# A change to a kernel

A Trainium2 kernel in raw Bass. Each change is traced through the code before it is run; then its result is given, and at the end why.

## The inputs

From the reference program:

~~~python
D_MODEL = 1024
BATCH = 1
SEQ = 1024
DEPTH = 1
DEC_BATCH = 1
DEC_SEQ = 32
PAST_LEN = 256
CHUNK = 64
D_SSM = D_MODEL // 2
SSM_GROUP_DIM = 16
SSM_GROUPS = D_SSM // SSM_GROUP_DIM
SSM_STATE = 64
D_POOL = D_MODEL // 2
POOL_WINDOWS = (2, 4, 8, 16)
POOL_GROUPS = len(POOL_WINDOWS)
POOL_GROUP_DIM = D_POOL // POOL_GROUPS
POOL_OUT_DIM = D_MODEL // POOL_GROUPS
POOL_MAXW = max(POOL_WINDOWS)
POOL_HIST = POOL_MAXW - 1
D_FF = 2816
D_IN_PROJ = D_SSM + D_POOL + 2 * D_MODEL
EPS = 1e-6
DT_MIN = 1e-3
DT_MAX = 1e-1
kernel_name = "gated_s5_pool_macaron_stream_step"
~~~

The reference program's inputs, by name, type and shape:

~~~text
x_prompt: float32 [1, 1024, 1024]
x_sample: float32 [1, 32, 1024]
state_ssm_re: float32 [1, 1, 32, 64]
state_ssm_im: float32 [1, 1, 32, 64]
cache_pool: float32 [1, 1, 15, 512]
ffn1_pre_g: float32 [1, 1024]
ffn1_w_in: float32 [1, 1024, 5632]
ffn1_w_out: float32 [1, 2816, 1024]
ffn1_post_g: float32 [1, 1024]
mix_pre_g: float32 [1, 1024]
w_in: float32 [1, 1024, 3072]
b_in: float32 [1, 3072]
ssm_lambda_re: float32 [1, 32, 64]
ssm_lambda_im: float32 [1, 32, 64]
ssm_log_step: float32 [1, 32]
ssm_b_re: float32 [1, 32, 64, 16]
ssm_b_im: float32 [1, 32, 64, 16]
ssm_c_re: float32 [1, 32, 16, 64]
ssm_c_im: float32 [1, 32, 16, 64]
ssm_d: float32 [1, 512]
ssm_w_glu: float32 [1, 512, 2048]
ssm_b_glu: float32 [1, 2048]
pool_w: float32 [1, 4, 128, 256]
pool_scale: float32 [1, 1024]
w_out: float32 [1, 1024, 1024]
mix_post_g: float32 [1, 1024]
ffn2_pre_g: float32 [1, 1024]
ffn2_w_in: float32 [1, 1024, 5632]
ffn2_w_out: float32 [1, 2816, 1024]
ffn2_post_g: float32 [1, 1024]
~~~

## The kernel

This version passes the check below. Parts that the changes do not touch are left out, as marked.

~~~python
from contextlib import ExitStack
from math import pi, sqrt
import numpy as np
import concourse.bass as bass
from concourse import mybir
F32 = mybir.dt.float32
F32R = mybir.dt.float32r
I32 = mybir.dt.int32
ACT = mybir.ActivationFunctionType
ALU = mybir.AluOpType
ds = bass.ds
P = 128
D = 1024
DT = D // P
# ... lines 15 to 17 left out
L = 8
KP, KS = SEQ // L, DEC // L
K = KP + KS
T = L * K
NB = 3
BW = T // NB
G, GC, NS = 32, 16, 64
NPAIR = G // 2
DS = 512
# ... lines 27 to 30 left out
V_PRE1, V_POST1, V_PREM, V_POSTM, V_PRE2, V_POST2, V_PSC, V_BIN, V_BGLU, V_D = 0, 8, 16, 24, 32, 40, 48, 56, 80, 96
# ... lines 32 to 36 left out
def of(f, x):
    if not isinstance(x, Along):
        return f(x)
    v = [f(x.a * k + x.b) for k in range(x.n)]
    step = v[1] - v[0]
    assert all(q - p == step for p, q in zip(v, v[1:])), v
    return v[0] if step == 0 else x.i * step + v[0]
class Plan:
    def __init__(self):
        self.unit, self.block, self.last = {}, {}, []
        self.n = 0
    def add(self, key, units, blocks_of_unit, together=False):
# ... lines 49 to 73 left out
UNITS = len(plan.last)
def layer(nc, a, outs):
    (y_prompt, y_sample, re_prompt, im_prompt, pool_prompt, re_sample, im_sample, pool_sample) = outs
    ctx = ExitStack()
    with ctx:
        def sb(name, shape, dt=F32, on=ctx):
            return on.enter_context(nc.sbuf_tensor(name, shape, dt))
        def sem(name):
            return ctx.enter_context(nc.semaphore(name))
        def scratch(name, shape):
            return nc.dram_tensor(name, shape, F32, kind="Internal").ap()
        h_dram = scratch("h_dram", (P, DT, T))
        u_dram = scratch("u_dram", (4, P, T))
# ... lines 87 to 94 stand in the diff
        rstd = sb("rstd", [P, T])
        ident = sb("ident", [P, P])
        ones = sb("ones", [P, P])
        vecs = sb("vecs", [P, P])
        ta = sb("ta", [P, 2, BW])
        tb = sb("tb", [P, 2, BW])
        std = sb("std", [P, BW])
        rpost = sb("rpost", [P, BW])
        sq = sb("sq", [P, 2, BW])
        ssum = sb("ssum", [P, 2, BW])
# ... lines 105 to 109 left out
        y_hi, y_lo, pl_hi, pl_lo = z_hi[:, 0:4], z_lo[:, 0:4], z_hi[:, 4:8], z_lo[:, 4:8]
# ... lines 111 to 121 left out
        with ExitStack() as s:
# ... lines 123 to 133 left out
            wlo = sb("wlo", [P, 2, NPAIR, 16], F32, s)
            whi = sb("whi", [P, 2, NPAIR, 8], F32, s)
            ctmp = sb("ctmp", [P, 2, NPAIR * GC], F32, s)
# ... lines 137 to 147 left out
            taps = sb("taps", [P, 2 * P], F32, s)
# ... lines 149 to 152 left out
            dst_ = sb("dst_", [P, 8], F32, s)
            bst = sb("bst", [P, 6], F32, s)
# ... lines 155 to 157 left out
            r4 = sb("r4", [P, 2, K], F32, s)
            vr = sb("vr", [P, 2, K], F32, s)
            vi = sb("vi", [P, 2, K], F32, s)
# ... lines 161 to 168 stand in the diff
            tail = sb("tail", [P, 4, 2, 16], F32, s)
        mt = [ta[:, 0, :], ta[:, 1, :], tb[:, 0, :]]
        og = [tb[:, 1, :], std[:, :], rpost[:, :]]
        prow = mtmp[0:16].rearrange("p a b c -> p (a b c)")[:, 0:2 * DS].rearrange("p (w d) -> p w d", w=2)
        bank = [ctx.enter_context(nc.psum_tensor(f"bank{i}", [P, 512], F32)) for i in range(8)]
        PA, PB, PC = bank[0:3], bank[3:6], bank[6:8]
        w_loaded = [sem(f"w_loaded{i}") for i in range(RAW_SLOTS)]
        glu_value_loaded = sem("glu_value_loaded")
        w_hi_done, w_ready, pe_block = sem("w_hi_done"), sem("w_ready"), sem("pe_block")
        const_ready, vec_loaded = sem("const_ready"), sem("vec_loaded")
        vec_mm, vec_ready = sem("vec_mm"), sem("vec_ready")
        x_loaded = [sem(f"x_loaded{i}") for i in range(9)]
        x_turned, x_dve, x_act = sem("x_turned"), sem("x_dve"), sem("x_act")
        sq_done, sum_done, stat_done, std_done, recip_done = (sem(n) for n in ("sq_done", "sum_done", "stat_done", "std_done", "recip_done"))
        zhi_done, z_ready, h_done, t_done = sem("zhi_done"), sem("z_ready"), sem("h_done"), sem("t_done")
        acc_zero, acc_done = sem("acc_zero"), sem("acc_done")
        in_free, ta_done, silu_done, h_mul, hid_hi_done, hid_ready, out_free = (
            {f: sem(f"{n}{f}") for f in (1, 2, 3)} for n in ("in_free", "ta_done", "silu_done", "h_mul", "hid_hi_done", "hid_ready", "out_free"))
        h_spilled, h_back = sem("h_spilled"), sem("h_back")
        own = {n: sem(f"{n}_step") for n in ("dve_prep", "dve_mix", "dve_pool", "act_prep", "pool_prep")}
        sp_loaded, sp_mm, sp_ev = sem("sp_loaded"), sem("sp_mm"), sem("sp_ev")
        prep_act, prep_dve = sem("prep_act"), sem("prep_dve")
        m_scaled, m_out = sem("m_scaled"), sem("m_out")
# ... lines 192 to 200 stand in the diff
        pool_free, gp_done = sem("pool_free"), sem("gp_done")
        side_loaded = [sem(f"side_loaded{i}") for i in range(2)]
        sig_m, merge_a, merge_t, merge_read = sem("sig_m"), sem("merge_a"), sem("merge_t"), sem("merge_read")
        dcol_done, y_turned, yrow_ready = sem("dcol_done"), sem("y_turned"), sem("yrow_ready")
        y_out = [sem(f"y_out{i}") for i in range(4)]
        state_out = sem("state_out")
        block = ctx.enter_context(nc.Block())
        cols = lambda b: slice(b * BW, (b + 1) * BW)
        def unit_source(key, g, q):
            if isinstance(key, tuple) and key[0] in (1, 2):
                f, what = key
                if what == "in":
                    c = of(lambda x: (2 * x + q // 2) * P + (q % 2) * DFF, g)
# ... lines 214 to 224 left out
        def load_unit(sp, key, g, q):
            name = key if isinstance(key, tuple) else (key,)
            u_of = lambda x: plan.unit[(*name, x) if key != "pool" else "pool"] + q
            slot = of(lambda x: u_of(x) % RAW_SLOTS, g)
            if isinstance(g, Along) or u_of(g) >= RAW_SLOTS:
                sp.wait_ge(w_ready, of(lambda x: u_of(x) - RAW_SLOTS + 1, g))
            src, form = unit_source(key, g, q)
            dst = w_raw[:, slot, :]
            if form == "k":
                dst = dst.rearrange("p (k n) -> p k n", k=DT)
            elif form == "g":
                dst = dst.rearrange("p (g o) -> p g o", g=4)
            elif form == "kh":
                dst = dst.rearrange("p (k h n) -> p k h n", k=4, h=2)
                sp.dma_start(dst[:, :, 0, :], src[:, :, 0, :]).then_inc(glu_value_loaded, 16)
                sp.wait_ge(glu_value_loaded, 16 * (2 * g + q + 1))
                sp.dma_start(dst[:, :, 1, :], src[:, :, 1, :]).then_inc(w_loaded[slot], 16)
                return
            sp.dma_start(dst, src).then_inc(w_loaded[slot], 16)
        def loaded_value(u):
            return 16 * (u // RAW_SLOTS + 1)
        def split_hi(act, u):
            slot = of(lambda x: x % RAW_SLOTS, u)
            out = of(lambda x: x % SPLIT_SLOTS, u)
            act.wait_ge(w_loaded[slot], of(loaded_value, u))
            if isinstance(u, Along) or u >= SPLIT_SLOTS:
                act.wait_ge(pe_block, of(lambda x: plan.last[x - SPLIT_SLOTS], u))
            nc.scalar.activation(w_hi[:, out, :], w_raw[:, slot, :], ACT.Copy).then_inc(w_hi_done, 1)
        def split_lo(dve, u):
            slot = of(lambda x: x % RAW_SLOTS, u)
            out = of(lambda x: x % SPLIT_SLOTS, u)
            dve.wait_ge(w_hi_done, of(lambda x: x + 1, u))
            nc.vector.tensor_tensor(w_lo[:, out, :], w_raw[:, slot, :], w_hi[:, out, :].bitcast(F32),
                                    ALU.subtract).then_inc(w_ready, 1)
# ... lines 259 to 267 left out
        def square(act, J, m, src):
# ... lines 269 to 271 left out
            nc.scalar.activation(sq[:, m % 2, :], src, ACT.Square).then_inc(sq_done, 1)
        def add_squares(pool, J):
            for m in range(1, DT):
# ... lines 275 to 279 left out
                nc.gpsimd.tensor_tensor(ssum[:, J % 2, :], sq[:, 0, :] if m == 1 else ssum[:, J % 2, :],
                                        sq[:, m % 2, :], ALU.add).then_inc(sum_done, 1)
        def stat(pe, J, out, free=None):
# ... lines 283 to 285 left out
            nc.tensor.matmul(out[:, 0:BW], ones[:, :], ssum[:, J % 2, :], start=True, stop=True).then_inc(stat_done, 1)
        def root(act, J, src):
# ... lines 288 to 290 left out
            nc.scalar.activation(std[:, :], src[:, 0:BW], ACT.Sqrt, bias=epsc[:, 0:1], scale=1.0 / D).then_inc(std_done, 1)
        def recip(dve, J, dst):
            dve.wait_ge(std_done, J + 1)
            nc.vector.reciprocal(dst, std[:, :]).then_inc(recip_done, 1)
        STAT_H = [PC[0], PC[1], PC[0]]
        def z_hi_part(act, stage, b, m, gain):
            if stage:
                act.wait_ge(h_done, 24 * (stage - 1) + 8 * b + m + 1)
            nc.scalar.activation(z_hi[:, m, cols(b)], xres[:, m, cols(b)], ACT.Copy,
                                 scale=vecs[:, gain + m:gain + m + 1]).then_inc(zhi_done, 1)
        def z_lo_part(dve, stage, b, m, gain):
            dve.wait_ge(zhi_done, 24 * stage + 8 * b + m + 1)
            nc.vector.scalar_tensor_tensor(z_lo[:, m, cols(b)], xres[:, m, cols(b)], vecs[:, gain + m:gain + m + 1],
                                           z_hi[:, m, cols(b)].bitcast(F32), ALU.mult, ALU.subtract).then_inc(z_ready, 1)
# ... lines 305 to 313 left out
        def residual_step(dve, stage, b, what, m):
# ... lines 315 to 319 left out
            nc.vector.scalar_tensor_tensor(ta[:, slot, :], acc[:, m, cols(b)], vecs[:, g:g + 1], rpost[:, :],
# ... lines 321 to 325 left out
            nc.vector.scalar_tensor_tensor(xres[:, m, cols(b)], ta[:, slot, :], 0.5 if stage != 2 else 1.0,
                                           xres[:, m, cols(b)], ALU.mult, ALU.add).then_inc(h_done, 1)
        def out_key(ph, g):
# ... lines 329 to 334 stand in the diff
            hs = of(lambda x: 2 * (x % 2), g)
            pe.wait_ge(w_ready, u + 2)
# ... lines 337 to 355 stand in the diff
            return {1: 1, 3: 2, 2: 3}[ph]
        def pe_last(pe, ph):
            st = stage_of(ph)
            def after(b):
                if b == 1:
                    stat(pe, job(st, "acc", 0), PA[0])
                if b == 2:
                    stat(pe, job(st, "acc", 1), PA[1])
                    stat(pe, job(st, "acc", 2), PA[2])
            pe_out(pe, ph, last_group(ph), after)
        def dve_last(dve, ph, next_units):
# ... lines 367 to 380 stand in the diff
                residual_step(dve, st, 0, *s)
            for b in (1, 2):
                recip(dve, job(st, "acc", b), rpost[:, :])
                if b == 2:
                    for u in next_units:
                        split_lo(dve, u)
# ... lines 387 to 389 left out
        def act_last(act, ph, next_units):
            st, g = stage_of(ph), last_group(ph)
            def sqa(b, m):
                act.wait_ge(out_free[ph], 24 * g + 8 * b + m + 1 + 26)
# ... lines 394 to 436 left out
        def pe_in(pe, f, g, hooks=None):
            z_all = 24 * (1 if f == 1 else 3)
            for q in range(4):
# ... lines 440 to 442 left out
                for b in range(NB):
                    out = (PA, PB)[q % 2][b][:, 0:BW]
                    if q % 2 == 0:
                        pe.wait_ge(in_free[f], of(lambda x: 3 * (2 * x + q // 2) + b + 1, g))
# ... lines 447 to 471 left out
        def dve_ffn_in(dve, f, g, before=None):
            for j, b, n in tile_blocks(g):
# ... lines 474 to 478 left out
                dve.wait_ge(pe_block, of(lambda x: plan.block[(f, "in", x)] + 6 * j + 3 + b + 1, g))
                s = (3 * j + b) % 2
                nc.vector.tensor_tensor(ta[:, s, :], PA[b][:, 0:BW], rstd[:, cols(b)], ALU.mult).then_inc(ta_done[f], 1)
                nc.vector.tensor_tensor(tb[:, s, :], PB[b][:, 0:BW], rstd[:, cols(b)], ALU.mult).then_inc(in_free[f], 1)
                dve.wait_ge(silu_done[f], n + 1)
                dve.wait_ge(in_free[f], n + 1 + 3)
# ... lines 485 to 487 left out
                nc.vector.tensor_tensor(hid_lo[:, hs, cols(b)], tb[:, s, :], hid_hi[:, hs, cols(b)].bitcast(F32),
                                        ALU.subtract).then_inc(hid_ready[f], 1)
# ... lines 490 to 494 left out
        def act_ffn_in(act, f, g, first=False, before=None):
            for j, b, n in tile_blocks(g):
# ... lines 497 to 505 left out
                if not first and j == 0 and b == 0:
                    act.wait_ge(pe_block, of(lambda x: plan.block[(f, "out", x - 2)] + 24, g))
                hs = of(lambda x: 2 * (x % 2) + j, g)
                nc.scalar.activation(hid_hi[:, hs, cols(b)], tb[:, s, :], ACT.Copy).then_inc(hid_hi_done[f], 1)
# ... lines 510 to 523 left out
        def dve_ffn(dve, f, before, next_units):
            if f == 2:
                dve.sem_inc(in_free[f], 3)
# ... lines 527 to 529 left out
            dve.sem_inc(out_free[f], 26)
# ... lines 531 to 554 left out
        def sp_ffn(sp, f, skip=0):
# ... lines 556 to 573 left out
        def vec_rows(sp):
# ... lines 575 to 580 left out
            for t in range(L):
                sp.dma_start(vrow[V_D:V_D + G, t * GC:(t + 1) * GC],
                             a["ssm_d"].rearrange("(g c) -> g c", c=GC)).then_inc(vec_loaded, 16)
# ... lines 584 to 598 left out
        def pe_start(pe):
            pe.wait_ge(const_ready, 5)
            pe.wait_ge(vec_loaded, VEC_DMAS)
            nc.tensor.transpose(PC[0][:, 0:P], vrow[:, :], ident[:, :]).then_inc(vec_mm, 1)
            F = 0
# ... lines 604 to 615 left out
        def empty_x(eng, copy, which, done):
            F = 0
            for tile in ORDER:
                for half in range(2):
                    if F % 2 == which:
                        eng.wait_ge(x_turned, F + 1)
                        src = bank[F % 6][:, :].rearrange("p (j t) -> p j t", j=4)
                        dst = xres[:, 4 * half:4 * half + 4, :]
                        if tile < 8:
                            copy(dst[:, :, tile * K:tile * K + KP], src[:, :, 0:P]).then_inc(done, 1)
# ... lines 626 to 662 left out
        class Steps:
            def __init__(self, eng, s, i=None, per=0, base=0):
                self.eng, self.s, self.i, self.per, self.base, self.n = eng, s, i, per, base, 0
            def do(self, ins):
                self.n += 1
                ins.then_inc(self.s, 1)
            def sync(self):
                if self.base + self.n > 0 or self.i is not None:
                    v = self.base + self.n
                    self.eng.wait_ge(self.s, v if self.i is None else self.i * self.per + v)
        def take(dst, src):
            return nc.vector.tensor_scalar(dst, src, 1.0, None, ALU.mult)
        def cmul(st, out, x, y, tmp, conj_x=False, neg_im=False):
# ... lines 676 to 703 left out
        def dve_prep_a(dve):
# ... lines 705 to 721 left out
            st.sync(); st.do(ts(v("t0"), v("th"), 1 / (2 * pi), MAGIC, ALU.mult, ALU.add))
            st.sync(); st.do(ts(v("n"), v("t0"), MAGIC, None, ALU.subtract))
            x = v("th")
            for c in (6.28125, 0.00193500518798828125, 3.0199159819567e-7):
                st.sync(); st.do(stt(v("r"), v("n"), -c, x, ALU.mult, ALU.add))
                x = v("r")
            st.sync(); st.do(ts(v("r"), v("r"), -3.1415925, 3.1415925, ALU.max, ALU.min))
# ... lines 729 to 734 stand in the diff
            nc.scalar.activation(v("sh"), v("r"), ACT.Sin, scale=0.5).then_inc(prep_act, 1)
        def dve_prep_b(dve, st):
            ts, stt, tt, cp = nc.vector.tensor_scalar, nc.vector.scalar_tensor_tensor, nc.vector.tensor_tensor, nc.vector.tensor_copy
            dve.wait_ge(prep_act, 2)
            st.do(tt(v("t0"), v("sh"), v("sh"), ALU.mult))
            st.sync(); st.do(ts(v("cs"), v("t0"), -2.0, 1.0, ALU.mult, ALU.add))
# ... lines 741 to 744 left out
            st.do(tt(v("t0"), lr, lr, ALU.mult))
            st.do(tt(v("t1"), li, li, ALU.mult))
# ... lines 747 to 762 left out
            def powers(tab, lo, n, by):
                st.sync()
                t = [ctmp[:, c, 0:NPAIR * n].rearrange("p (j k) -> p j k", k=n) for c in range(2)]
                cmul(st, [tab[:, c, :, by + 1 if lo else by + 1:by + 1 + n] for c in range(2)],
                     [tab[:, c, :, lo:lo + n] for c in range(2)],
                     [tab[:, c, :, by:by + 1].broadcast_to([P, NPAIR, n]) for c in range(2)], t)
# ... lines 769 to 775 left out
            x = ("cs", "sn")
            for y in (("w2r", "w2i"), ("w4r", "w4i"), ("w8r", "w8i")):
# ... lines 778 to 783 stand in the diff
                x = y
            st.sync()
            for c, n in enumerate(("w8r", "w8i")):
                st.do(cp(wlo[:, c, :, 0:1], v(n).unsqueeze(2)))
                st.do(nc.vector.memset(whi[:, c, :, 0:1], 1.0 - c))
                st.do(tt(v(("rhr", "rhi")[c]), v("m8"), sp_[:, (H0R, H0I)[c]:(H0R, H0I)[c] + 16], ALU.mult))
            def spread(tab, lo, n, by):
                st.sync()
                t = [ctmp[:, c, 0:NPAIR * n].rearrange("p (j k) -> p j k", k=n) for c in range(2)]
                cmul(st, [tab[:, c, :, by + 1:by + 1 + n] for c in range(2)],
                     [tab[:, c, :, lo:lo + n] for c in range(2)],
# ... lines 795 to 808 stand in the diff
            v0 = plan.block[("mix", 0)]
            return i * 18 + (v0 + 3 * q + b + 1)
        def pe_mix(pe):
# ... lines 812 to 814 left out
            with pe.Fori(0, 4) as i:
                for q in range(6):
                    pe.wait_ge(w_ready, i * 6 + (plan.unit[("mix", 0)] + q + 1))
                    slot = (plan.unit[("mix", 0)] + q) % SPLIT_SLOTS
                    for b in range(NB):
                        pe.wait_ge(m_scaled, i * 18 + (3 * q + b + 1))
                        for k in range(DT):
# ... lines 822 to 828 stand in the diff
                    if q in (3, 5):
                        pe_y(pe, i, q // 2 - 1)
        def pe_tables(pe, i):
            pe.wait_ge(pq_ready, i + 1)
            pe.wait_ge(e_read, i * 2 + 1)
            for c in range(2):
                for p in range(4):
                    mm = nc.tensor.transpose(PB[c][:, p * P:(p + 1) * P], pt[:, c, p].rearrange("p s c -> p (s c)"), ident[:, :])
                mm.then_inc(prep_mm, 1)
            for p in range(4):
                for c in range(2):
                    mm = nc.tensor.matmul(PB[2][32 * p:32 * p + 32, 0:P], bbst[:, c, p].rearrange("p g c -> p (g c)"),
                                          qt[:, c, p, 0:L, :].rearrange("p k c -> p (k c)"), start=(c == 0), stop=(c == 1))
            mm.then_inc(prep_mm, 1)
        def pe_states(pe, i, hf):
            if hf == 0:
                pe.wait_ge(prep_ev, i * 3 + 3)
                pe.wait_ge(ur_loaded, (i + 1) * 128)
            else:
                pe.wait_ge(e_read, i * 2 + 2)
# ... lines 849 to 854 left out
            mm.then_inc(e_mm, 1)
        def pe_y(pe, i, hf):
            if hf == 0:
                pe.wait_ge(toep_loaded, (i + 1) * 128)
            pe.wait_ge(hb_ready, i * 2 + (hf + 1))
            pe.wait_ge(y_ev, i * 2 + (hf + 1))
# ... lines 861 to 870 left out
            mm.then_inc(y_mm, 1)
        DVE_PER = 82
        def dve_mix(dve):
            tt, stt, cp = nc.vector.tensor_tensor, nc.vector.scalar_tensor_tensor, nc.vector.tensor_copy
            dve.wait_ge(h_spilled, 48)
            dve.sem_inc(m_scaled, 3)
            dve.sem_inc(e_read, 1)
            dve.sem_inc(y_ev, 1)
# ... lines 879 to 882 left out
            with dve.Fori(0, 4) as i:
                st = Steps(dve, own["dve_mix"], i, DVE_PER, 2)
                st.sync()
                pairs = lambda tab, c: tab[:, c, ds(i * 4, 4)]
                def evac(q):
                    for b in range(NB):
                        dve.wait_ge(pe_block, mix_block(i, q, b))
                        dve.wait_ge(m_out, i * 18 + (3 * q + b + 1))
                        tt(mt[b], PA[b][:, 0:BW], rstd[:, cols(b)], ALU.mult).then_inc(m_scaled, 1)
                split_lo(dve, mix_unit(i, 2))
                dve.wait_ge(y_mm, i * 2 + 1)
                shp = lambda k: [P, 4, k, GC]
                tmp = lambda k: [mtmp[:, c, :, 0:k * GC].rearrange("p j (k c) -> p j k c", c=GC) for c in range(2)]
# ... lines 896 to 901 stand in the diff
                for c in range(2):
                    st.do(nc.vector.memset(bbst[:, c], 0.0))
                st.do(take(dst_[:, :], vecs[:, ds(i * 8 + V_D, 8)]))
                st.do(take(bst[:, 0:1], vecs[:, ds(i * 1 + V_BIN, 1)]))
                st.do(take(bst[:, 1:2], vecs[:, ds(i * 1 + (V_BIN + 4), 1)]))
                st.do(take(bst[:, 2:6], vecs[:, ds(i * 4 + (V_BIN + 8), 4)]))
                st.sync()
                for c in range(2):
                    for h in range(2):
                        rows = slice(64 * h, 64 * h + 64)
# ... lines 912 to 924 stand in the diff
                cmul(st, wtv, [pairs(whi, c).unsqueeze(3).broadcast_to(w4) for c in range(2)],
                     [pairs(wlo, c).unsqueeze(2).broadcast_to(w4) for c in range(2)], tw)
                st.sync()
                st.do(cp(wt[:, :, :, KP:K], wt[:, :, :, 0:KS]))
# ... lines 929 to 936 stand in the diff
                evac(3)
                split_lo(dve, mix_unit(i, 6))
                dve_y(dve, st, i, 0)
                evac(4)
                split_lo(dve, mix_unit(i, 7))
                dve_states(dve, st, i, 1)
                evac(5)
                dve_y(dve, st, i, 1)
                assert st.n == DVE_PER, st.n
        def dve_states(dve, st, i, hf):
            tt, stt, cp = nc.vector.tensor_tensor, nc.vector.scalar_tensor_tensor, nc.vector.tensor_copy
            dve.wait_ge(e_mm, i * 2 + (hf + 1))
# ... lines 949 to 953 left out
            tt(r4[:, :, :], E[0], w[1], ALU.mult).then_inc(e_read, 1)
            dve.wait_ge(e_read, i * 2 + (hf + 2))
# ... lines 956 to 963 left out
            flat = lambda x: x.rearrange("p q k -> p (q k)")
            dd = flat(dec[:, 2 * hf:2 * hf + 2, :])
            st.do(nc.vector.tensor_tensor_scan(flat(r1[:, :, :]), dd, flat(vr[:, :, :]), 0.0, ALU.mult, ALU.add))
            st.do(nc.vector.tensor_tensor_scan(flat(r2[:, :, :]), dd, flat(vi[:, :, :]), 0.0, ALU.mult, ALU.add))
# ... lines 968 to 970 left out
            for c in range(2):
                st.do(take(hfin[:, c, ds(i * 4 + 2 * hf, 2)].unsqueeze(2), hb[:, c, :, KP:KP + 1]))
                st.do(take(hfin[:, 2 + c, ds(i * 4 + 2 * hf, 2)].unsqueeze(2), hb[:, c, :, K:K + 1]))
            st.sync()
            for c in range(2):
                st.do(take(hb[:, c, :, KP:KP + 1], sp_[:, ds(i * 4 + (2 * hf + (H0R, H0I)[c]), 2)].unsqueeze(2)))
            st.sync()
            dve.sem_inc(hb_ready, 1)
# ... lines 979 to 984 stand in the diff
                ins = stt(yv[:, j, :], ur[:, g, :], dst_[:, g:g + 1], PC[h][:, qq * K:(qq + 1) * K], ALU.mult, ALU.add)
                if j < 3:
                    st.do(ins)
            ins.then_inc(y_ev, 1)
            dve.wait_ge(y_ev, i * 2 + (hf + 2))
            st.sync()
            st.do(tt(ya[:, :, :], yv[:, :, :], yv[:, :, :], ALU.mult))
            st.sync()
            st.do(nc.vector.tensor_scalar(ya[:, :, :], ya[:, :, :], 0.044715, 1.0, ALU.mult, ALU.add))
            st.sync()
# ... lines 995 to 1008 stand in the diff
                        act.wait_ge(m_scaled, i * 18 + (3 * q + b + 1 + 3))
                        fn = ACT.Sigmoid if q > 1 else ACT.Identity
                        if q == 1:
                            nc.scalar.activation(up[:, ds(i * T + b * BW, BW)], mt[b], fn, bias=bst[:, 1:2]).then_inc(m_out, 1)
                            continue
                        n = (0, None, 1, 2, 3, 4)[q]
                        act.wait_ge(m_stored[b], i * 80 + 16 * (n + 1))
                        nc.scalar.activation(og[b], mt[b], fn, bias=bst[:, q:q + 1]).then_inc(m_out, 1)
                    for b in range(NB):
                        if q == 1:
                            continue
                        act.wait_ge(m_out, i * 18 + (3 * q + b + 1 + 3))
                        if q == 0:
                            act.dma_start(u_dram[ds(i, 1), :, cols(b)].rearrange("o p t -> p (o t)"), og[b]).then_inc(m_stored[b], 16)
                        else:
                            act.dma_start(gate_dram[ds(i * 4 + q - 2, 1), :, cols(b)].rearrange("o p t -> p (o t)"),
                                          og[b]).then_inc(m_stored[b], 16)
# ... lines 1026 to 1040 stand in the diff
                    evac(q)
                    if q in (3, 4):
                        split_hi(act, mix_unit(i, q + 3))
                    if q in (3, 5):
# ... lines 1045 to 1053 stand in the diff
                sp.wait_ge(y_ev, i * 2 + 1)
                for s in range(L):
# ... lines 1056 to 1061 stand in the diff
                                 taps_dram.rearrange("(g c) x -> c g x", c=GC)[:, :, P - GC * s:2 * P - GC * s]).then_inc(toep_loaded, 16)
            for q in range(3, 6):
                load_unit(sp, "mix", 0, q)
            with sp.Fori(0, 3) as j:
                load_unit(sp, "mix", Along(j, 3, 1, 1), 0)
# ... lines 1067 to 1073 stand in the diff
            tt, cp, ts = nc.gpsimd.tensor_tensor, nc.gpsimd.tensor_copy, nc.gpsimd.tensor_scalar
            for g in range(4):
                w = 2 << g
# ... lines 1077 to 1087 left out
                src, dst = ext, sum_a
                for level in range(g + 1):
# ... lines 1090 to 1095 left out
                    src, dst = dst, src
# ... lines 1097 to 1104 left out
                pool.sem_inc(pooled, 1)
        MIX_END = plan.block["pool"]
        def pe_after(pe):
            pe.wait_ge(tail_ready, 1)
            nc.tensor.transpose(PB[0][0:64, 0:P], hfin[:, :, :].rearrange("p a j -> p (a j)"), ident[:, :])
            for w in range(2):
                for g in range(4):
                    mm = nc.tensor.transpose(PB[1 + w][0:16, g * P:(g + 1) * P], tail[:, g, w, :], ident[:, :])
            mm.then_inc(last_mm, 1)
            pe.wait_ge(pl_ready, 4)
            u = plan.unit["pool"]
            pe.wait_ge(w_ready, u + 1)
            for m in range(DT):
                for b in range(NB):
                    n = NB * m + b
                    if n >= 2:
                        pe.wait_ge(gp_done, n - 1)
                    three(PC[n % 2][:, 0:BW], wslices(u % SPLIT_SLOTS, m * P, m * P + P),
# ... lines 1123 to 1134 stand in the diff
                if m >= 2:
                    dve.wait_ge(gp_stored[m % 2], 16 * (m // 2))
                for b in range(NB):
                    n = NB * m + b
                    dve.wait_ge(pe_block, MIX_END + n + 1)
                    nc.vector.scalar_tensor_tensor(gp_out[:, m % 2, cols(b)], PC[n % 2][:, 0:BW], vecs[:, V_PSC + m:V_PSC + m + 1],
                                                   gp_in[:, m % 2, cols(b)], ALU.mult, ALU.mult).then_inc(gp_done, 1)
        def act_after(act):
            act.wait_ge(pe_block, MIX_END)
# ... lines 1144 to 1149 stand in the diff
                nc.scalar.activation(prow[:, w, :], PB[1 + w][0:16, :], ACT.Copy).then_inc(last_ev, 1)
            split_hi(act, plan.unit["pool"] + 2)
            act.wait_ge(last_ev, 3)
            for n, out in enumerate((re_prompt, im_prompt, re_sample, im_sample)):
                act.dma_start(out.rearrange("(j g) s -> j (g s)", g=2), hfrow[16 * n:16 * n + 16, :]).then_inc(state_out, 16)
            for w, out in enumerate((pool_prompt, pool_sample)):
# ... lines 1156 to 1168 stand in the diff
            for m in range(DT + 1):
                if m < DT:
                    if m >= 2:
# ... lines 1172 to 1176 left out
            sp.wait_ge(pl_ready, 4)
# ... lines 1178 to 1192 left out
        def pe_glu(pe, g):
            for q in range(2):
                u = plan.unit[("glu", g)] + q
                m = 2 * g + q
                pe.wait_ge(w_ready, u + 1)
                for b in range(NB):
                    pe.wait_ge(in_free[3], 3 * m + b + 1)
                    for h, out in ((0, PA), (1, PB)):
                        for k in range(4):
                            c0 = (2 * k + h) * P
                            mm = three(out[b][:, 0:BW], wslices(u % SPLIT_SLOTS, c0, c0 + P),
# ... lines 1204 to 1210 stand in the diff
                pe_glu(pe, g)
                pe_out(pe, 3, g - 1)
            pe_last(pe, 3)
        def dve_glu(dve, g):
            stt, tt = nc.vector.scalar_tensor_tensor, nc.vector.tensor_tensor
            for q in range(2):
                m = 2 * g + q
                split_lo(dve, plan.unit[("glu", g)] + q + 2)
                for b in range(NB):
# ... lines 1220 to 1223 left out
                    stt(ta[:, s, :], PA[b][:, 0:BW], vecs[:, V_BGLU + m:V_BGLU + m + 1], tb[:, s, :], ALU.add, ALU.mult).then_inc(in_free[3], 1)
                    dve.wait_ge(in_free[3], n + 1 + 3)
# ... lines 1226 to 1228 left out
                    tt(tb[:, s, :], ta[:, s, :], pr, ALU.add).then_inc(h_mul[3], 1)
                    dve.wait_ge(hid_hi_done[3], n + 1)
                    hs = m % 4
                    tt(hid_lo[:, hs, cols(b)], tb[:, s, :], hid_hi[:, hs, cols(b)].bitcast(F32), ALU.subtract).then_inc(hid_ready[3], 1)
        def act_glu(act, g):
            for q in range(2):
                m = 2 * g + q
                split_hi(act, plan.unit[("glu", g)] + q + 2)
                for b in range(NB):
                    n = NB * m + b
                    s = n % 2
                    act.wait_ge(pe_block, plan.block[("glu", g)] + 3 * q + b + 1)
                    if n >= 2:
                        act.wait_ge(hid_ready[3], n - 1)
                    nc.scalar.activation(tb[:, s, :], PB[b][:, 0:BW], ACT.Sigmoid,
                                         bias=vecs[:, V_BGLU + 8 + m:V_BGLU + 9 + m]).then_inc(sig_m, 1)
# ... lines 1245 to 1252 left out
                    nc.scalar.activation(hid_hi[:, hs, cols(b)], tb[:, s, :], ACT.Copy).then_inc(hid_hi_done[3], 1)
        def dve_merge(dve, next_units):
            dve.wait_ge(acc_zero, 2)
            dve.sem_inc(in_free[3], 3)
            dve.sem_inc(out_free[3], 26)
# ... lines 1258 to 1282 left out
        def pe_end(pe):
            F = 0
            for tile in TILES:
# ... lines 1286 to 1289 left out
                for half in range(2):
# ... lines 1291 to 1293 left out
                    for j in range(4):
                        m = 4 * half + j
                        src = xres[:, m, :]
                        if tile == 8:
                            src = dcol[:, m, :]
                        else:
                            src = src[:, tile * K:tile * K + KP]
# ... lines 1301 to 1303 left out
        def act_end(act):
            F = 0
            for tile in TILES:
                rows = DEC if tile == 8 else P
                for half in range(2):
# ... lines 1309 to 1311 left out
                    nc.scalar.activation(yrow[0:rows, tile % 4, 512 * half:512 * half + 512], PB[F % 3][0:rows, :],
                                         ACT.Copy).then_inc(yrow_ready, 1)
# ... lines 1314 to 1342 left out
        def _(pool):
# ... lines 1344 to 1355 left out
            pool.wait_ge(pl_ready, 4)
# ... lines 1357 to 1385 left out
        def _(dve):
            dve.wait_ge(vec_mm, 1)
            nc.vector.tensor_copy(vecs[:, :], PC[0][:, 0:P]).then_inc(vec_ready, 1)
# ... lines 1389 to 1394 left out
            dve.sem_inc(in_free[1], 3)
# ... lines 1396 to 1398 left out
            before = lambda st: (lambda b: recip_row(dve, st, b))
# ... lines 1400 to 1413 left out
        def _(pe):
            pe_start(pe)
            pe_ffn(pe, 1)
            pe.sem_inc(y_mm, 1)
# ... lines 1418 to 1456 left out
~~~

## The check

Each version is built for the chip and then run in the instruction-level simulator with its race detector on. The run must end, and the outputs must be finite and agree with the reference within bounds. A version can fail by a data race, a semaphore race, a deadlock, NaN or inf, wrong values, a read of memory that it has not written, or a refusal by the build. The simulator fills memory that was never written with NaN and refuses most reads of bytes that still belong to an earlier tile. The race detector takes semaphore waits and drains, with what follows from them, as order. Queue order serves between TensorE's matmuls and transposes, except in the row-tile case below; on another engine it does not order a compute instruction's write after an earlier compute instruction's read, whatever the distance. It also counts as data races, when nothing orders them, two engines on one PSUM bank and 32-partition quadrant, reads included; two matmuls from different row tiles of one tiling mode into one bank and quadrant; and two Pool instructions in which different Q7 cores both read or both write the same 16 partitions, the cores being counted from each operand's start partition. A wait on an engine's compute instruction covers its earlier compute instructions. Most reads of SBUF or PSUM bytes last written under another tensor's name are refused, padding included.

## Change 1, to the kernel above

~~~diff
--- before.py
+++ after.py
@@ -87,8 +87,7 @@
         gate_dram = scratch("gate_dram", (2 * DT, P, T))
         prod_dram = scratch("prod_dram", (DT, P, T))
         taps_dram = scratch("taps_dram", (P, 2 * P))
-        yhi_dram = scratch("yhi_dram", (DS, L, K))
-        ylo_dram = scratch("ylo_dram", (DS, L, K))
+        y_dram = scratch("y_dram", (DS, L, K))
         w_raw = sb("w_raw", [P, RAW_SLOTS, WU])
         w_hi = sb("w_hi", [P, SPLIT_SLOTS, WU], F32R)
         w_lo = sb("w_lo", [P, SPLIT_SLOTS, WU], F32R)
@@ -161,8 +160,6 @@
             hb = sb("hb", [P, 2, 2, K + 1], F32, s)
             yv = sb("yv", [P, 4, K], F32, s)
             ya = sb("ya", [P, 4, K], F32, s)
-            yhs = sb("yhs", [P, 4, K], F32R, s)
-            yls = sb("yls", [P, 4, K], F32R, s)
             up = sb("up", [P, 4 * T], F32, s)
             ext = sb("ext", [P, L, K + 4], F32, s)
             sum_a = sb("sum_a", [P, L, K + 4], F32, s)
@@ -192,9 +189,10 @@
         m_stored = [sem(f"m_stored{b}") for b in range(NB)]
         pq_ready, prep_mm, prep_ev = sem("pq_ready"), sem("prep_mm"), sem("prep_ev")
         taps_stored, toep_loaded, ur_loaded = sem("taps_stored"), sem("toep_loaded"), sem("ur_loaded")
-        e_mm, e_read, hb_ready, y_mm, y_ev, gelu_in, sig_done, y_full, yhs_done, yls_done, y_stored = (
-            sem(n) for n in ("e_mm", "e_read", "hb_ready", "y_mm", "y_ev", "gelu_in", "sig_done", "y_full", "yhs_done", "yls_done", "y_stored"))
-        y_loaded, pooled, pl_hi_done, pl_ready = sem("y_loaded"), sem("pooled"), sem("pl_hi_done"), sem("pl_ready")
+        e_mm, e_read, hb_ready, y_mm, y_ev, gelu_in, sig_done, y_full, y_stored = (
+            sem(n) for n in ("e_mm", "e_read", "hb_ready", "y_mm", "y_ev", "gelu_in", "sig_done", "y_full", "y_stored"))
+        y_loaded = [sem(f"y_loaded{j}") for j in range(4)]
+        y_hi_done, y_ready, pooled, pl_hi_done, pl_ready = sem("y_hi_done"), sem("y_ready"), sem("pooled"), sem("pl_hi_done"), sem("pl_ready")
         hist_mm, hist_ev, tail_ready, last_mm, last_ev = sem("hist_mm"), sem("hist_ev"), sem("tail_ready"), sem("last_mm"), sem("last_ev")
         gp_loaded = [sem(f"gp_loaded{i}") for i in range(2)]
         gp_stored = [sem(f"gp_stored{i}") for i in range(2)]
@@ -329,6 +327,12 @@
             return (ph, "out", g) if ph != 3 else ("merge", g)
         def in_key(ph, g):
             return (ph, "in", g) if ph != 3 else ("glu", g)
+        AROUND = [PC[0], PC[1], PA[0], PB[0], PA[1], PB[1], PA[2], PB[2]]
+        def out_bank(n, last):
+            turns = 8 if last else 16
+            index = lambda k: k % 8 if k < turns else k % 2
+            before = [k for k in range(n) if index(k) == index(n)]
+            return AROUND[index(n)], before[-1] if before else None
         def pe_out(pe, ph, g, after=None):
             u = of(lambda x: plan.unit[out_key(ph, x)], g)
             s0 = of(lambda x: plan.unit[out_key(ph, x)] % SPLIT_SLOTS, g)
@@ -337,19 +341,26 @@
             for b in range(NB):
                 pe.wait_ge(hid_ready[ph], of(lambda x: 6 * x + 3 + b + 1, g))
                 for m in range(DT):
-                    pe.wait_ge(out_free[ph], of(lambda x: 24 * x + 8 * b + m + 25, g))
-                    out = PC[m % 2][:, 0:BW]
+                    n = 8 * b + m
+                    out, before = out_bank(n, bool(after))
+                    out = out[:, 0:BW]
+                    if before is not None:
+                        pe.wait_ge(out_free[ph], of(lambda x: 24 * x + before + 27, g))
+                    elif n < 2:
+                        pe.wait_ge(out_free[ph], of(lambda x: 24 * x + n + 25, g))
+                    else:
+                        pe.wait_ge(in_free[ph], of(lambda x: 3 * (2 * min(x + 1, last_group(ph)) + 1) + (n - 2) // 2 + 4, g))
                     for k in range(2):
                         mm = three(out, wslices((s0 + k) % SPLIT_SLOTS, m * P, m * P + P),
                                    (hid_hi[:, hs + k, cols(b)], hid_lo[:, hs + k, cols(b)]), k == 0, k == 1)
                     mm.then_inc(pe_block, 1)
                 if after:
                     after(b)
-        def dve_out(dve, ph, g, b, m):
+        def dve_out(dve, ph, g, b, m, last=False):
             dve.wait_ge(pe_block, of(lambda x: plan.block[out_key(ph, x)] + 8 * b + m + 1, g))
             dst = acc[:, m, cols(b)]
             dve.wait_ge(out_free[ph], of(lambda x: 24 * x + 8 * b + m + 3, g))
-            nc.vector.tensor_tensor(dst, dst, PC[m % 2][:, 0:BW], ALU.add).then_inc(out_free[ph], 1)
+            nc.vector.tensor_tensor(dst, dst, out_bank(8 * b + m, last)[0][:, 0:BW], ALU.add).then_inc(out_free[ph], 1)
         def last_group(ph):
             return (FG if ph != 3 else MG) - 1
         def stage_of(ph):
@@ -367,14 +378,14 @@
             st, g = stage_of(ph), last_group(ph)
             for b in range(2):
                 for m in range(DT):
-                    dve_out(dve, ph, g, b, m)
+                    dve_out(dve, ph, g, b, m, True)
             recip(dve, job(st, "acc", 0), rpost[:, :])
             dve.wait_ge(recip_done, job(st, "acc", 0) + 1)
             if st < 3:
                 split_lo(dve, out_unit(ph, g) + 2)
             steps = list(residual(dve, st, 0))
             for m in range(DT):
-                dve_out(dve, ph, g, 2, m)
+                dve_out(dve, ph, g, 2, m, True)
                 for s in steps[2 * m:2 * m + 2]:
                     residual_step(dve, st, 0, *s)
             for s in steps[2 * DT:]:
@@ -729,6 +740,17 @@
             st.sync()
             dve.sem_inc(prep_dve, 1)
             return st
+        def unit_modulus(st, re, im, t0, t1):
+            tt = nc.vector.tensor_tensor
+            st.sync()
+            st.do(tt(t0, re, re, ALU.mult))
+            st.do(tt(t1, im, im, ALU.mult))
+            st.sync(); st.do(tt(t0, t0, t1, ALU.add))
+            st.sync(); st.do(nc.vector.tensor_scalar(t0, t0, -0.5, 1.5, ALU.mult, ALU.add))
+            st.sync()
+            st.do(tt(re, re, t0, ALU.mult))
+            st.do(tt(im, im, t0, ALU.mult))
+            st.sync()
         def act_prep(act):
             act.wait_ge(prep_dve, 2)
             nc.scalar.activation(v("sn"), v("r"), ACT.Sin).then_inc(prep_act, 1)
@@ -778,6 +800,7 @@
                 st.sync()
                 cmul(st, (v(y[0]), v(y[1])), (v(x[0]), v(x[1])), (v(x[0]), v(x[1])), (v("t0"), v("t1")))
                 x = y
+            unit_modulus(st, v("w8r"), v("w8i"), v("t0"), v("t1"))
             x = "mag"
             for y in ("m2", "m4", "m8"):
                 st.sync(); st.do(tt(v(y), v(x), v(x), ALU.mult))
@@ -795,14 +818,15 @@
                      [tab[:, c, :, by:by + 1].broadcast_to([P, NPAIR, n]) for c in range(2)], t)
             for n in (1, 2, 4, 8):
                 spread(wlo, 0, n, n - 1)
-            st.sync()
+            flat = lambda tab, c: tab[:, c].rearrange("p j k -> p (j k)")
+            unit_modulus(st, flat(wlo, 0), flat(wlo, 1), ctmp[:, 0, :], ctmp[:, 1, :])
             for c in range(2):
                 st.do(cp(whi[:, c, :, 1:2], wlo[:, c, :, 15:16]))
             spread(whi, 1, 1, 1)
             spread(whi, 1, 1, 2)
             spread(whi, 1, 3, 3)
             spread(whi, 1, 1, 6)
-            st.sync()
+            unit_modulus(st, flat(whi, 0), flat(whi, 1), ctmp[:, 0, 0:8 * NPAIR], ctmp[:, 1, 0:8 * NPAIR])
         def mix_unit(i, q):
             return Along(i, 4, 6, plan.unit[("mix", 0)] + q)
         def mix_block(i, q, b):
@@ -822,7 +846,7 @@
                             mm = three(PA[b][:, 0:BW], wslices(slot, k * P, k * P + P),
                                        (z_hi[:, k, cols(b)], z_lo[:, k, cols(b)]), k == 0, k == DT - 1)
                         mm.then_inc(pe_block, 1)
-                    if q == 0:
+                    if q == 1:
                         pe_tables(pe, i)
                     if q in (2, 4):
                         pe_states(pe, i, q // 2 - 1)
@@ -896,6 +920,7 @@
                 per_k = lambda tab, c, k: pairs(tab, c).unsqueeze(3).broadcast_to(shp(k))
                 per_c = lambda tab, c, k: pairs(tab, c).unsqueeze(2).broadcast_to(shp(k))
                 cmul(st, (pt[:, 0], pt[:, 1]), [per_k(arev, c, L) for c in range(2)], [per_c(bb, c, L) for c in range(2)], tmp(L))
+                evac(0)
                 st.sync()
                 cmul(st, (qt[:, 0], qt[:, 1]), [per_k(apw, c, L + 1) for c in range(2)], [per_c(cc, c, L + 1) for c in range(2)],
                      tmp(L + 1), neg_im=True)
@@ -912,13 +937,14 @@
                         st.do(take(bbst[rows, c, :, h, :], bb[rows, c, ds(i * 4, 4)]))
                 st.sync()
                 dve.sem_inc(pq_ready, 1)
-                evac(0)
+                split_lo(dve, mix_unit(i, 3))
+                evac(1)
                 for c in range(2):
                     dve.wait_ge(prep_mm, i * 3 + (c + 1))
                     cp(bint[:, c].rearrange("p j s -> p (j s)"), PB[c][:, :]).then_inc(prep_ev, 1)
                 dve.wait_ge(prep_mm, i * 3 + 3)
                 cp(taps[:, P:2 * P], PB[2][:, 0:P]).then_inc(prep_ev, 1)
-                split_lo(dve, mix_unit(i, 3))
+                split_lo(dve, mix_unit(i, 4))
                 w4 = [P, 4, L, 16]
                 wtv = [wt[:, c, :, 0:KP].rearrange("p j (a b) -> p j a b", b=16) for c in range(2)]
                 tw = [mtmp[:, c, :, 0:KP].rearrange("p j (a b) -> p j a b", b=16) for c in range(2)]
@@ -929,8 +955,6 @@
                 st.do(tt(dec[:, :, :], sm[:, S["m8"], ds(i * 4, 4)].unsqueeze(2).broadcast_to([P, 4, K]),
                          mask[:, :].unsqueeze(1).broadcast_to([P, 4, K]), ALU.mult))
                 st.sync()
-                evac(1)
-                split_lo(dve, mix_unit(i, 4))
                 evac(2)
                 split_lo(dve, mix_unit(i, 5))
                 dve_states(dve, st, i, 0)
@@ -979,6 +1003,7 @@
         def dve_y(dve, st, i, hf):
             tt, stt = nc.vector.tensor_tensor, nc.vector.scalar_tensor_tensor
             dve.wait_ge(y_mm, i * 2 + (hf + 2))
+            dve.wait_ge(y_stored, i * 256 + 128 * (hf + 1))
             for j in range(4):
                 qq, h = j // 2, j % 2
                 g = 4 * hf + j
@@ -995,14 +1020,11 @@
             tt(ya[:, :, :], ya[:, :, :], yv[:, :, :], ALU.mult).then_inc(gelu_in, 1)
             dve.wait_ge(sig_done, i * 2 + (hf + 1))
             tt(yv[:, :, :], yv[:, :, :], ya[:, :, :], ALU.mult).then_inc(y_full, 1)
-            dve.wait_ge(yhs_done, i * 2 + (hf + 1))
-            tt(yls[:, :, :], yv[:, :, :], yhs[:, :, :].bitcast(F32), ALU.subtract).then_inc(yls_done, 1)
         def act_mix(act):
             act.wait_ge(h_spilled, 48)
             act.sem_inc(m_out, 3)
             for b in range(NB):
                 act.sem_inc(m_stored[b], 16)
-            act.sem_inc(y_stored, 256)
             with act.Fori(0, 4) as i:
                 def evac(q):
                     for b in range(NB):
@@ -1026,15 +1048,6 @@
                 def gelu(hf):
                     act.wait_ge(gelu_in, i * 2 + (hf + 1))
                     nc.scalar.activation(ya[:, :, :], ya[:, :, :], ACT.Sigmoid, scale=2 * sqrt(2 / pi)).then_inc(sig_done, 1)
-                    act.wait_ge(y_full, i * 2 + (hf + 1))
-                    act.wait_ge(y_stored, i * 512 + 256 * (hf + 1))
-                    nc.scalar.activation(yhs[:, :, :], yv[:, :, :], ACT.Copy).then_inc(yhs_done, 1)
-                    act.wait_ge(yls_done, i * 2 + (hf + 1))
-                    act.wait_ge(yhs_done, i * 2 + (hf + 1))
-                    for dram, src in ((yhi_dram, yhs), (ylo_dram, yls)):
-                        for t in range(L):
-                            act.dma_start(dram.rearrange("(g c) t k -> c g t k", c=GC)[:, ds(i * 8 + 4 * hf, 4), t, :],
-                                          src[GC * t:GC * t + GC, :, :].bitcast(F32)).then_inc(y_stored, 16)
                 for q in range(6):
                     if q < 4:
                         split_hi(act, mix_unit(i, q + 2))
@@ -1045,9 +1058,13 @@
                         gelu(q // 2 - 1)
         def sp_mix(sp):
             sp.wait_ge(h_spilled, 48)
+            sp.sem_inc(y_stored, 128)
+            def store_y(i, hf):
+                sp.wait_ge(y_full, i * 2 + (hf + 1))
+                for t in range(L):
+                    sp.dma_start(y_dram.rearrange("(g c) t k -> c g t k", c=GC)[:, ds(i * 8 + 4 * hf, 4), t, :],
+                                 yv[GC * t:GC * t + GC, :, :]).then_inc(y_stored, 16)
             def side(i):
-                sp.wait_ge(prep_ev, i * 3 + 3)
-                sp.dma_start(taps_dram, taps[:, :]).then_inc(taps_stored, 16)
                 for b in range(NB):
                     sp.wait_ge(m_stored[b], i * 80 + 32)
                 sp.wait_ge(y_mm, i * 2 + 1)
@@ -1056,6 +1073,8 @@
                     sp.dma_start(ur[GC * s:GC * s + GC, :, :],
                                  u_dram.rearrange("j (g c) (s k) -> j s c g k", c=GC, s=L)[ds(i, 1), s]
                                  .rearrange("o c g k -> (o c) g k")).then_inc(ur_loaded, 16)
+                sp.wait_ge(prep_ev, i * 3 + 3)
+                sp.dma_start(taps_dram, taps[:, :]).then_inc(taps_stored, 16)
                 sp.wait_ge(taps_stored, i * 16 + 16)
                 for s in range(L):
                     sp.dma_start(toep[GC * s:GC * s + GC, :, :],
@@ -1067,7 +1086,13 @@
                 side(j)
                 for q in range(1, 6):
                     load_unit(sp, "mix", Along(j, 3, 1, 1), q)
+                    if q in (3, 4):
+                        store_y(j, q - 3)
             side(3)
+            load_unit(sp, "pool", 0, 0)
+            store_y(3, 0)
+            load_unit(sp, "glu", 0, 0)
+            store_y(3, 1)
         def pool_windows(pool):
             pool.wait_ge(h_spilled, 48)
             st = Steps(pool, own["pool_prep"])
@@ -1123,12 +1148,15 @@
                           (pl_hi[:, m // 2, cols(b)], pl_lo[:, m // 2, cols(b)]), True, True).then_inc(pe_block, 1)
         def dve_after(dve):
             dve.wait_ge(pooled, 4)
-            dve.wait_ge(yls_done, 8)
             dve.sem_inc(tail_ready, 1)
             for g in range(4):
                 dve.wait_ge(pl_hi_done, g + 1)
                 nc.vector.tensor_tensor(pl_lo[:, g, :], up[:, g * T:(g + 1) * T], pl_hi[:, g, :].bitcast(F32),
                                         ALU.subtract).then_inc(pl_ready, 1)
+            for j in range(4):
+                dve.wait_ge(y_hi_done, j + 1)
+                y = y_lo[:, j]
+                nc.vector.tensor_tensor(y, y.bitcast(F32), y_hi[:, j].bitcast(F32), ALU.subtract).then_inc(y_ready, 1)
             split_lo(dve, plan.unit["pool"] + 2)
             for m in range(DT):
                 dve.wait_ge(gp_loaded[m % 2], 16 * (m // 2 + 1))
@@ -1144,6 +1172,9 @@
             for g in range(4):
                 act.wait_ge(pooled, g + 1)
                 nc.scalar.activation(pl_hi[:, g, :], up[:, g * T:(g + 1) * T], ACT.Copy).then_inc(pl_hi_done, 1)
+            for j in range(4):
+                act.wait_ge(y_loaded[j], 16)
+                nc.scalar.activation(y_hi[:, j], y_lo[:, j].bitcast(F32), ACT.Copy).then_inc(y_hi_done, 1)
             act.wait_ge(last_mm, 1)
             nc.scalar.activation(hfrow[:, :], PB[0][0:64, 0:P], ACT.Copy).then_inc(last_ev, 1)
             for w in range(2):
@@ -1156,13 +1187,11 @@
                 act.dma_start(out, prow[1:16, w, :]).then_inc(state_out, 16)
             act.wait_ge(state_out, 96)
         def sp_after(sp):
-            load_unit(sp, "pool", 0, 0)
-            load_unit(sp, "glu", 0, 0)
             load_unit(sp, "glu", 0, 1)
             sp.wait_ge(pe_block, MIX_END)
-            sp.wait_ge(y_stored, 256 * 9)
-            sp.dma_start(y_hi.bitcast(F32), yhi_dram.rearrange("(j p) t k -> p j (t k)", p=P)).then_inc(y_loaded, 16)
-            sp.dma_start(y_lo.bitcast(F32), ylo_dram.rearrange("(j p) t k -> p j (t k)", p=P)).then_inc(y_loaded, 16)
+            sp.wait_ge(y_stored, 128 * 9)
+            for j in range(4):
+                sp.dma_start(y_lo[:, j].bitcast(F32), y_dram[j * P:(j + 1) * P].rearrange("p t k -> p (t k)")).then_inc(y_loaded[j], 16)
             sp.wait_ge(tail_ready, 1)
             for b in range(NB):
                 sp.wait_ge(m_stored[b], 16 * 21)
@@ -1204,7 +1233,7 @@
                                        (y_hi[:, k, cols(b)], y_lo[:, k, cols(b)]), k == 0, k == 3)
                     mm.then_inc(pe_block, 1)
         def pe_merge(pe):
-            pe.wait_ge(y_loaded, 32)
+            pe.wait_ge(y_ready, 4)
             pe.wait_ge(last_ev, 3)
             pe_glu(pe, 0)
             for g in range(1, MG):
~~~

### Trace

1. The hunks, in order.
- DRAM: `yhi_dram`/`ylo_dram` become `y_dram`. SBUF: `yhs`/`yls` are gone.
- Semaphores: `yhs_done`/`yls_done` are gone. `y_loaded` becomes four. `y_hi_done` and `y_ready` are new.
- `out_bank` and `AROUND` spread `pe_out`/`dve_out` over PC, PA and PB, with new waits on `out_free` and `in_free`. `dve_last` passes `True`.
- `unit_modulus` is applied to w8, `wlo` and `whi`.
- `pe_mix`: `pe_tables` moves from q == 0 to q == 1.
- `dve_mix`: `evac(0)` moves up behind the `pt` cmul. `evac(1)` and the splits move.
- `dve_y`: a wait on `y_stored`, and no `yls`. `act_mix` loses the y stores. `sp_mix` gains `store_y`, and the taps store moves behind the `ur` loads.
- `dve_after`/`act_after` split y in place. `sp_after` loads four parts. `pe_merge` waits `y_ready` 4.

2. `out_bank(n, last)`, ordinary group. n = 0..15 use index n % 8, and n = 16..23 use n % 2. For n = 8 the earlier user is 0, for n = 16 it is 8, and for n = 18 it is 16. The read of tile k raises `out_free` to 26 + 24x + k + 1 = 24x + k + 27, the wait in the diff. For n = 0 and 1, 24x + n + 25 is the read of tile 22 or 23 of group x - 1.

3. Do n = 2..7 overwrite PA/PB before the "in" tiles are read? The last tile of group x+1 on bank b is number 6(x+1) + 3 + b, and its `in_free` value is that plus 4. The diff waits 3 * (2(x+1) + 1) + (n - 2)//2 + 4, with (n - 2)//2 = 0, 0, 1, 1, 2, 2 for PA0, PB0, PA1, PB1, PA2, PB2. The values are equal. In the FFN the `in_free` increment sits on the PB read, behind the PA read on DVE.

4. Does the next `pe_in` write PA/PB before `dve_out` has read them? n = 23 waits for tile 21 on `out_free`, and tile 15 is the last on PA/PB. DVE reads are in program order and a wait covers earlier ones. For the last group, tiles 2..7 are the only ones on PA/PB. n = 15 waits for tile 13 before `stat` writes PA[0]. This holds. `bool(after)` on PE and `True` in `dve_last` agree. The order of in and out groups in `dve_ffn` is left out.

5. `unit_modulus`: `flat(wlo, c)` is [P, 256] and `ctmp[:, c, :]` is NPAIR * GC = 256. For `whi`, 8 * 16 = 128 on both sides. Each dependent step has `st.sync()` before it, and a last one follows. The factor 1.5 - 0.5|w|² is a Newton step to modulus 1, so the values stay sound.

6. `pe_tables` after q == 1: PE at q = 1, b waits `m_scaled` 18i + 3 + b + 1, which is `evac(0)` for b (3 + 18i + b + 1). DVE now issues `evac(0)` before `pq_ready`, and `evac(1)` after it. PE needs only unit 1 of the iteration, split in the previous one by `mix_unit(i, 7)`, or before the loop at i = 0. There is no cycle.

7. What does an early `evac(0)` release? Each `tt(mt[b], ...)` raises `m_scaled` to 18i + b + 4. ACT waits exactly that: `act.wait_ge(m_scaled, i * 18 + (3 * q + b + 1 + 3))`, with q = 0. It then waits `m_stored[b]` at i * 80 + 16, which at i = 0 is met by the initial `act.sem_inc(m_stored[b], 16)`. It then runs `nc.scalar.activation(og[b], mt[b], fn, bias=bst[:, q:q + 1])`, reading `bst[:, 0:1]`.

8. Who writes `bst[:, 0:1]`? DVE does: `st.do(take(bst[:, 0:1], vecs[:, ds(i * 1 + V_BIN, 1)]))`, in each trip. In the old order this stood before `pq_ready` and `evac(0)`, so a wait on `m_scaled` covered it. In the new order DVE issues the cmul of `pt`, `evac(0)`, sync, the cmul of `qt`, the memsets of `bbst`, `take(dst_)`, and only then the takes into `bst`. The `m_scaled` increments of `evac(0)` come from earlier instructions and say nothing about the later takes.

9. Is there another order between ACT's read and DVE's write? For read before write, DVE would have to wait on `m_out` 18i + 4 or more, the value after ACT's q = 0 activation for b = 0. Its `evac(0)` waits `m_out` 18i + b + 1, which the previous trip's q = 5 supplies (at i = 0 the initial 3). The next `m_out` wait is in `evac(1)`, behind the takes. The `st.sync()` calls wait on DVE's own `dve_mix_step`. For write before read, ACT would need `pq_ready`, the step semaphore or a later `m_scaled`. It waits on none before q = 0. Nothing orders the pair.

10. By hand at i = 0: PE finishes q = 0. DVE scales b = 0 and raises `m_scaled` from 3 to 4. ACT passes and reads `bst[:, 0:1]` while DVE has `evac` b = 1, 2 and the long `qt` products ahead. No printed line has written `bst` by then, so the bias would be NaN or old bytes, and goes through `og` into `u_dram`. At i = 1 the read would take group 0's bias column. All three b tiles and all four trips have the same gap. For q ≥ 1 the takes precede `evac(q)`, so `bst[:, 1:6]` is ordered before its readers.

11. Is `bst[:, q]` for q = 5 of trip i read before the next trip rewrites it? DVE's `evac(0)` of trip i+1 waits `m_out` 18(i+1) + b + 1, the q = 5 activation, and precedes the takes. That side closes. Only column 0 is broken.

12. `yv` and the store: `dve_y` waits `y_stored` 256i + 128(hf+1). The initial 128 plus 8 DMAs of 16 per half equals that, so the earlier store is complete. `store_y` waits `y_full`, the last write of `yv`. The total 128 * 9 matches. The full count means the data has landed, as the Trainium skill's "DMA: Bandwidth & Descriptors" page states.

13. y split: `y_lo` aliases `z_lo[:, 0:4]`, loaded after `pe_block` MIX_END, one semaphore per part. ACT writes `y_hi` behind `y_loaded[j]` and MIX_END. DVE subtracts in place behind `y_hi_done`, and PE waits `y_ready` 4. It closes. The taps store still follows `prep_ev` and precedes the `toep` loads by `taps_stored`.

14. Weighing: the bank rotation, the y path and the normalisation hold on the printed lines. The moved `evac(0)` leaves ACT's read of `bst[:, 0:1]` and DVE's write of it without order on every schedule, in every trip. Unwritten or stale bias and NaN in `u_dram` are consequences of the same fault, and depend on timing. The forecast is a data race on `bst` between ScalarE and VectorE, with an unwritten read as the nearest alternative report.

Verdict before the run: it fails with a data race (chance of passing: 4 in 100).

### Result

The version read memory that it had not written, or went out of bounds.

~~~text
RuntimeError: Attempt to read data for sbuf tensor bst (id: 62) accessed memory that's potentially conflicting with
  - acc (line 80, 
~~~

## Trying a fix

Step 8 found this fault. At i = 0, ACT's q = 0 activation reads `bst[:, 0:1]` before DVE's takes, so the bytes still carry another name, here `acc`. The message is cut after "line 80,". The repair puts the takes before `evac(0)`, whose `m_scaled` increments then cover them.

~~~diff
--- before.py
+++ after.py
@@ -921,4 +921,7 @@
                 per_c = lambda tab, c, k: pairs(tab, c).unsqueeze(2).broadcast_to(shp(k))
                 cmul(st, (pt[:, 0], pt[:, 1]), [per_k(arev, c, L) for c in range(2)], [per_c(bb, c, L) for c in range(2)], tmp(L))
+                st.do(take(bst[:, 0:1], vecs[:, ds(i * 1 + V_BIN, 1)]))
+                st.do(take(bst[:, 1:2], vecs[:, ds(i * 1 + (V_BIN + 4), 1)]))
+                st.do(take(bst[:, 2:6], vecs[:, ds(i * 4 + (V_BIN + 8), 4)]))
                 evac(0)
                 st.sync()
@@ -928,7 +931,4 @@
                     st.do(nc.vector.memset(bbst[:, c], 0.0))
                 st.do(take(dst_[:, :], vecs[:, ds(i * 8 + V_D, 8)]))
-                st.do(take(bst[:, 0:1], vecs[:, ds(i * 1 + V_BIN, 1)]))
-                st.do(take(bst[:, 1:2], vecs[:, ds(i * 1 + (V_BIN + 4), 1)]))
-                st.do(take(bst[:, 2:6], vecs[:, ds(i * 4 + (V_BIN + 8), 4)]))
                 st.sync()
                 for c in range(2):
~~~

ACT's wait on `m_scaled` now covers the three takes. The earlier trip's ACT reads of `bst` precede its second `sig_done`, on which DVE waits in `dve_y`, so rewriting the columns is ordered too. Three counted steps only move, so `DVE_PER` stays 82, and no wait or space is added. The remaining risk is a fault that the early stop hid, in the bank rotation, the y path or the left-out lines. Chance of passing: 80 in 100.

The patched version passed the check.

The run confirms that placing the takes ahead of `evac(0)` is enough under the check; the patched version was not run on a chip. This cures the fault: the first `m_scaled` increment of each trip now follows the bias columns. `evac(0)` still precedes the `qt` products, so no part of the change is lost. The bank rotation, the y path and the normalisation passed only together, and no run tested them alone.

## Why change 1 failed

The check's stated rule decides the case: most reads of SBUF or PSUM bytes last written under another tensor's name are refused. A semaphore wait on an engine's compute instruction covers that instruction and its earlier compute instructions, not its later ones. Before the change the takes stood before `pq_ready` and `evac(0)`, so ACT's existing wait protected them.

A chip would be harmed (not run): the engines are ordered only by semaphores, so a leftover bias could reach `u_dram`, and later trips could use the previous column.

The trace in hindsight. The forecast kind of failure was wrong, though steps 7 to 10 reached the real lines. Step 14 went wrong. It called the unwritten bias a timing-dependent consequence and ranked the race on `bst` first.

It assumed without checking that the missing order would be reported before the bytes were examined. A race needs both accesses, and the write comes later in DVE's queue. Step 10's own event list shows that ACT's first read can come well before it, so the rule on foreign bytes applies at the read itself.

Step 10's "NaN or old bytes" should also have led to that rule, since `bst` lives in the inner stack `s` and may reuse bytes.

The counts rechecked in steps 2 to 4, 6, 9 and 12 hold for the failing version. The patched version keeps those waits and moves only the takes. Step 11's order for columns 1 to 5 rested on the takes standing behind `evac(0)`; in the patched version it rests on `sig_done` instead.

To carry over. When a semaphore-raising evacuation is moved ahead of setup code, check every operand its waiter reads, bias columns included, against writes now left behind it. If the first trip's read can precede the first write, rank the unwritten or foreign-bytes read above the race.
